# A change to a kernel

A Trainium2 kernel in Tile. Each change is traced through the code before it is run; then its result is given, and at the end why.

## The inputs

From the reference program:

~~~python
D_MODEL = 1024
BATCH = 1
SEQ = 256
DEPTH = 1
GLA_HEADS = 4
GLA_DK = D_MODEL // 2
GLA_DV = D_MODEL
GLA_DKH = GLA_DK // GLA_HEADS
GLA_DVH = GLA_DV // GLA_HEADS
GATE_RANK = 16
GATE_TAU = 16.0
CHUNK = 64
CONV_DIM = D_MODEL
CONV_WIDTH = 3
IN_SIZES = (GLA_DK, GLA_DK, GLA_DV, GATE_RANK, GLA_DV, CONV_DIM, CONV_DIM, CONV_DIM, D_MODEL, D_MODEL)
IN_COLS = sum(IN_SIZES)
IN_SPLITS = tuple(int(s) for s in np.cumsum(IN_SIZES)[:-1])
N_GROUPS = 8
EXPERTS_PER_GROUP = 8
N_EXPERTS = N_GROUPS * EXPERTS_PER_GROUP
TOP_K = 2
D_EXPERT = D_MODEL // 2
MOE_BLOCK = 256
EPS = 1e-6
kernel_name = "hybrid_gla_shortconv_hiermoe_adaln"
_drawn_inputs = setup_inputs
def setup_inputs(seed: int = 0) -> dict:
    key = jax.random.key(seed)
    ks = jax.random.split(key, 24)
    D, L = D_MODEL, DEPTH
    def nrm(k, shape, scale):
        return jax.random.normal(k, shape, jnp.float32) * scale
    return {
        "x": nrm(ks[0], (BATCH, SEQ, D), 1.0),
        "c": nrm(ks[1], (BATCH, D), 1.0),
        "mod_w": nrm(ks[2], (L, D, 6 * D), 0.5 * D ** -0.5),
        "mod_b": nrm(ks[3], (L, 6 * D), 0.02),
        "norm1_g": 1.0 + nrm(ks[4], (L, D), 0.02),
        "w_in": nrm(ks[5], (L, D, IN_COLS), D ** -0.5),
        "gate_w2": nrm(ks[6], (L, GATE_RANK, GLA_DK), GATE_RANK ** -0.5),
        "gate_b": nrm(ks[7], (L, GLA_DK), 0.1),
        "gla_norm_g": 1.0 + nrm(ks[8], (L, GLA_DV), 0.02),
        "conv_w": nrm(ks[9], (L, CONV_WIDTH, CONV_DIM), CONV_WIDTH ** -0.5),
        "w_gla_out": nrm(ks[10], (L, GLA_DV, D), GLA_DV ** -0.5),
        "w_conv_out": nrm(ks[11], (L, CONV_DIM, D), CONV_DIM ** -0.5),
        "w_out": nrm(ks[12], (L, D, D), D ** -0.5),
        "norm2_g": 1.0 + nrm(ks[13], (L, D), 0.02),
        "router_group_w": nrm(ks[14], (L, D, N_GROUPS), D ** -0.5),
        "router_group_b": nrm(ks[15], (L, N_GROUPS), 0.01),
        "router_expert_w": nrm(ks[16], (L, D, N_EXPERTS), D ** -0.5),
        "router_expert_b": nrm(ks[17], (L, N_EXPERTS), 0.01),
        "expert_w1": nrm(ks[18], (L, N_EXPERTS, D, D_EXPERT), D ** -0.5),
        "expert_w3": nrm(ks[19], (L, N_EXPERTS, D, D_EXPERT), D ** -0.5),
        "expert_w2": nrm(ks[20], (L, N_EXPERTS, D_EXPERT, D), D_EXPERT ** -0.5),
        "final_norm_g": 1.0 + nrm(ks[21], (D,), 0.02),
    }
def setup_inputs(seed=0):
    import zlib
    import numpy as np
    out = dict(_drawn_inputs(seed))
    spreads = {}
    factors = {'norm1_g': 5.977,
     'gate_w2': 3.72,
     'gate_b': 8.0,
     'gla_norm_g': 64.0,
     'norm2_g': 24.999,
     'router_group_b': 64.0,
     'router_expert_b': 64.0,
     'final_norm_g': 7.704}
    for name, (base, spread) in spreads.items():
        noise = np.random.default_rng([zlib.crc32(name.encode()), seed]).standard_normal(out[name].shape)
        drawn = base * np.exp(spread * noise) if base else spread * noise
        out[name] = __import__('jax').numpy.asarray(drawn.astype(out[name].dtype))
    for name, factor in factors.items():
        out[name] = (out[name] * factor).astype(out[name].dtype)
    return out
~~~

## The kernel

This version passes the check below. Parts that the changes do not touch are left out, as marked.

~~~python
from contextlib import ExitStack
import concourse.bass as bass
import concourse.tile as tile
from concourse import mybir
from concourse._compat import with_exitstack
F32 = mybir.dt.float32
F32R = mybir.dt.float32r
BF = mybir.dt.bfloat16
I32 = mybir.dt.int32
U32 = mybir.dt.uint32
AF = mybir.ActivationFunctionType
OP = mybir.AluOpType
AX = mybir.AxisListType
D = 1024
KT = 8
TOK = 256
TT = 2
H = 4
NE = 64
CAP = 32
EPG = 4
NGRP = NE // EPG
NU = 12
NOV = 15
EPS = 1e-6
CB, CN1, CN2, CGG, CCW, CGB, NCOL = 0, 48, 56, 64, 72, 96, 100
class Stream:
    def __init__(self, nc, pool, ring, blocks, units):
        self.nc, self.pool, self.ring, self.blocks, self.units = nc, pool, ring, blocks, units
        self.nb, self.at, self.left = 0, {}, [0] * (ring.shape[1] // 4)
        self.tiles, self.tags, self.n = {}, {}, 0
    def bfree(self, i):
        if self.nb < len(self.blocks):
            key, src = self.blocks[self.nb]
            self.nb += 1
            self.at[key] = i
            self.nc.sync.dma_start(self.ring[:, i], src)
            return
        self.left[i // 4] += 1
        if self.left[i // 4] == 4:
            self.free(i // 4)
    def block(self, *key):
        return self.ring[:, self.at[key]]
    def bdone(self, *key):
        self.bfree(self.at.pop(key))
    def slot(self, tag):
        if isinstance(tag, int):
            return self.ring[:, 4 * tag:4 * tag + 4].rearrange("p a b -> p (a b)")
        return self.pool.tile([128, 4096], F32, name="unit", tag=tag)
    def free(self, tag):
        if self.n == len(self.units):
            return
        key, pieces = self.units[self.n]
        self.n += 1
        t = self.slot(tag)
        self.tiles[key], self.tags[key] = t, tag
        for dst, src in pieces:
            self.nc.sync.dma_start(dst(t), src)
    def done(self, key, keep=False):
        tag = self.tags.pop(key)
        del self.tiles[key]
        if not keep:
            self.free(tag)
        return tag
@with_exitstack
def trunk_kernel(ctx: ExitStack, tc: tile.TileContext, xT: bass.AP, c: bass.AP, modw: bass.AP,
# ... lines 67 to 69 left out
    V, S, T, G = nc.vector, nc.scalar, nc.tensor, nc.gpsimd
    sm = ctx.enter_context(tc.tile_pool(name="sm", bufs=1))
    big = ctx.enter_context(tc.tile_pool(name="big", bufs=1))
    pm = ctx.enter_context(tc.tile_pool(name="pm", bufs=1, space=bass.MemoryType.PSUM))
    pz_cm = tc.tile_pool(name="pz", bufs=1, space=bass.MemoryType.PSUM)
    pz = pz_cm.__enter__()
    ctx.enter_context(tc.manual_schedule())
    rot = {"m": 0, "z": 0}
    mring = [0, 1]
    def mt(*shape):
        i = mring[rot["m"] % len(mring)]
        rot["m"] += 1
        return pm.tile([128, *(shape or (512,))], F32, name="m", tag=f"M{i}")
    def zt(*shape):
        i = rot["z"] % 4
        rot["z"] += 1
        return pz.tile([128, *(shape or (2, TOK))], F32, name="z", tag=f"Z{i}")
    def bcast_rows(ap, n):
        return bass.AP(tensor=ap.tensor, offset=ap.offset, ap=[[0, 128], [1, n]])
    def fl(t):
        return t.rearrange("p a b -> p (a b)")
    worder = ["v0", "v1", "q", "k", "r0", "r1", "c0", "c1", "h0", "h1", "b0", "b1",
              "a0", "a1", "g0", "g1", "A0", "A1", "C0", "C1", "O0", "O1"]
    wpos = {n: i for i, n in enumerate(worder)}
    items = [("vA", "v0", i) for i in range(4)] + [("qA", "q", 0), ("qA", "q", 1)]
    items += [("vB", "v1", i) for i in range(4)] + [("qB", "q", 2), ("qB", "q", 3)]
    for n in worder[3:]:
        items += [(n[0], n, i) for i in range(4)]
    mods = [10, 11, 12, 13, 14, *range(21, 33), 40, 42, 43, 45, 46, 47, 48, 49, 50, 51, 53, 54, 55, 56, 58]
    assert len(mods) == 32
    mod_at = {b: (4 + n // 4, n % 4) for n, b in enumerate(mods)}
    blocks = []
    for j in range(len(items) + 3):
        if j < len(items):
            kind, n, i = items[j]
            if kind[0] == "v":
                o = 2 * (kind == "vB")
                blocks += [(("m", o, i), modw[o, :, 1024 * i:1024 * i + 1024]),
                           (("m", o + 1, i), modw[o + 1, :, 1024 * i:1024 * i + 1024])]
            blocks.append((("w", n, i), win[wpos[n], :, 1024 * i:1024 * i + 1024]))
        if j - 3 in mod_at:
            m, i = mod_at[j - 3]
            blocks.append((("m", m, i), modw[m, :, 1024 * i:1024 * i + 1024]))
    units = []
    last = NGRP - 1
    for g in range(NGRP):
        for u in range(NU):
            if g < last or u < KT:
                units.append((("e", g, u), [(lambda t: t, ew[g, u])]))
                continue
            hh, fp = (u - KT) // 2, (u - KT) % 2
            pieces = []
            for i in range(2):
                f = KT + 2 * fp + i
                src = ew[g, f].rearrange("p (j d) -> p j d", j=EPG)[:, :, 512 * hh:512 * hh + 512]
                pieces.append((lambda t, i=i: t[:, 2048 * i:2048 * i + 2048].rearrange("p (j d) -> p j d", j=EPG),
                               src))
            units.append((("e", g, u), pieces))
    ring = big.tile([128, 16, 1024], F32, name="ring", tag="R")
    st = Stream(nc, big, ring, blocks, units)
    def unit(*u):
        return st.tiles[u].rearrange("p (b k) -> p b k", b=4)
    xt = big.tile([128, 4, 1024], F32, name="xt", tag="T5")
    cB, scr = xt[:, 2], xt[:, 3]
    xres = xt[:, 0:2].rearrange("p a (k t) -> p (a k) t", t=TOK)
    for i in range(2):
        nc.sync.dma_start(xres[:, 4 * i:4 * i + 4], xT[:, 4 * i:4 * i + 4])
    nc.sync.dma_start(cB, bcast_rows(c, D))
    colt = sm.tile([128, NCOL], F32, name="colt")
    S.dma_start(colt, cols)
    e11 = big.tile([128, 4096], F32, name="e11", tag="T11")
    smask = e11[:, 0:1024]
# ... lines 142 to 145 left out
    gt2 = sm.tile([128, 1024], F32, name="gt")
    wrt = gt2[:, 0:576].rearrange("p (k e) -> p k e", k=KT)
    rbt = gt2[:, 576:648]
    for i in range(16):
        st.bfree(i)
    G.iota(jp, pattern=[[1, 128]], base=0, channel_multiplier=-1)
    onesf = sm.tile([128, 128], F32, name="onesf")
    V.memset(onesf, 1.0)
    epsc = sm.tile([128, 1], F32, name="epsc")
    V.memset(epsc, EPS)
    onec = onesf[:, 0:1]
    ident = sm.tile([128, 128], F32, name="ident")
    V.tensor_scalar(ident, jp, 0.0, None, op0=OP.is_equal)
    cmask = sm.tile([128, 128], I32, name="cmask")
    V.tensor_scalar(cmask, jp, 0.0, None, op0=OP.is_ge)
    V.memset(cmask[0:64, 64:128], 0)
    tri = sm.tile([128, 128], BF, name="tri")
    V.tensor_scalar(tri, jp, 0.0, None, op0=OP.is_gt)
    onesb = sm.tile([128, 128], BF, name="onesb")
    V.memset(onesb, 1.0)
    io = sm.tile([128, 128], F32, name="io")
    G.iota(io, pattern=[[1, 128]], base=0, channel_multiplier=0, allow_small_or_imprecise_dtypes=True)
    iog = sm.tile([128, NGRP + 4], F32, name="iog")
# ... lines 169 to 172 left out
    P1 = sm.tile([128, 2, TT, 128], F32, name="P1")
# ... lines 174 to 176 left out
    scr2 = sm.tile([128, 256], F32, name="scr2")
    modc = sm.tile([128, 48], F32, name="modc")
    dum = sm.tile([128, 1], F32, name="dum")
    def mod_blk(i, b):
        V.scalar_tensor_tensor(scr, st.block("m", i, b), 1.0, cB, op0=OP.mult, op1=OP.mult,
                               accum_out=modc[:, 4 * i + b:4 * i + b + 1])
        st.bdone("m", i, b)
    def mod_add(i):
        s = slice(4 * i, 4 * i + 4)
        V.tensor_add(modc[:, s], modc[:, s], colt[:, CB + 4 * i:CB + 4 * i + 4])
    tmp = big.tile([128, 2, KT, TOK], F32, name="tmp", tag="T8")
    xnt, hf = tmp[:, 0], tmp[:, 1]
    A1 = sm.tile([128, KT], F32, name="A1")
    hhl = big.tile([128, 2, KT, TOK], F32R, name="hhl", tag="T4")
    hl = (hhl[:, 0], hhl[:, 1])
    b1 = sm.tile([128, KT], F32, name="b1")
    def xnorm(k):
        V.tensor_mul(xnt[:, k], xres[:, k], rstd1)
    def h_mod(k):
        i, b = k // 4, k % 4
        if k > 0:
            mod_blk(2 * i, b)
            mod_blk(2 * i + 1, b)
        S.activation(A1[:, k:k + 1], modc[:, 8 * i + b:8 * i + b + 1], AF.Identity,
                     scale=colt[:, CN1 + k:CN1 + k + 1], bias=b1[:, k:k + 1])
        sh = modc[:, 8 * i + 4 + b:8 * i + 5 + b]
        S.activation(sh, sh, AF.Identity, bias=colt[:, CB + 8 * i + 4 + b:CB + 8 * i + 5 + b])
        S.activation(hf[:, k], xnt[:, k], AF.Identity, scale=A1[:, k:k + 1], bias=sh)
        S.copy(hl[0][:, k], hf[:, k])
    def h_lo(k):
        V.tensor_sub(hl[1][:, k], hf[:, k], hl[0][:, k].bitcast(F32))
    V.tensor_mul(xnt[:, 0:4], xres[:, 0:4], xres[:, 0:4])
    S.activation(xnt[:, 4:8], xres[:, 4:8], AF.Square)
    S.activation(cB, cB, AF.Silu)
    S.activation(dum, epsc, AF.Sqrt)
    for n in (4, 2, 1):
        V.tensor_add(xnt[:, 0:n], xnt[:, 0:n], xnt[:, n:2 * n])
    ps = mt(2, 256)
    for tt in range(TT):
        T.matmul(ps[:, tt, 0:1], xnt[:, 0, 128 * tt:128 * tt + 128], onec, start=True, stop=True)
    rc = sm.tile([128, TT], F32, name="rc")
    S.activation(rc, ps[:, :, 0], AF.Sqrt, bias=epsc, scale=1.0 / D)
    for i in range(2):
        V.tensor_scalar(b1[:, 4 * i:4 * i + 4], colt[:, CB + 8 * i:CB + 8 * i + 4], 1.0, None, op0=OP.add)
    V.tensor_mul(b1, b1, colt[:, CN1:CN1 + 8])
    mod_blk(0, 0)
    V.reciprocal(rc, rc)
    pr1 = mt()
    for tt in range(TT):
        T.transpose(pr1[:, 128 * tt:128 * tt + 128], rc[:, tt:tt + 1].to_broadcast([128, 128]), ident)
    rstd1 = pr1[:, :TOK]
    mod_blk(1, 0)
    xnorm(0)
    P = {}
    for b, (kind, n, i) in enumerate(items):
        P.setdefault(n if kind[0] not in "vq" else kind, b)
    sp = {}
    def split_h(b):
        if b >= len(items):
            return
        kind, n, i = items[b]
        if b % 2 == 0:
            sp[b // 2] = big.tile([128, 2, 2, 1024], F32R, name="sp", tag=f"T{6 + b // 2 % 2}")
        S.copy(sp[b // 2][:, b % 2, 0], st.block("w", n, i))
    def split_l(b):
        if b >= len(items):
            return
        kind, n, i = items[b]
        t = sp[b // 2][:, b % 2]
        V.tensor_sub(t[:, 1], st.block("w", n, i), t[:, 0].bitcast(F32))
        st.bdone("w", n, i)
    PASSES = ((0, 0), (0, 1), (1, 0))
    def mm_blk(b, ps, rhs, k0=0, k1=KT, clear=True):
        t = sp[b // 2][:, b % 2].rearrange("p s (k m) -> p s k m", k=KT)
        for k in range(k0, k1):
            for n, (ws, rs) in enumerate(PASSES):
                T.matmul(ps, t[:, ws, k], rhs[rs][:, k], start=(clear and k == 0 and n == 0),
                         stop=(k == KT - 1 and n == 2), skip_group_check=True)
    def mm_q(b, kind, i, pq):
        t = sp[b // 2][:, b % 2].rearrange("p s (j k m) -> p s j k m", j=2, k=4)
        for j in range(2):
            for k in range(4):
                for n, (ws, rs) in enumerate(PASSES):
                    T.matmul(pq[i % 2][:, j], t[:, ws, j, k], hl[rs][:, k + 4 * (i // 2)],
                             start=(kind == "qA" and j == 0 and k == 0 and n == 0),
                             stop=(kind == "qB" and j == 1 and k == 3 and n == 2), skip_group_check=True)
    def mm_v(b, kk, pv):
        t = sp[b // 2][:, b % 2]
        for tt in range(TT):
            for n, (ws, rs) in enumerate(PASSES):
                for hh in range(2):
                    T.matmul(pv[tt][hh], hl[rs][:, kk, 128 * tt:128 * tt + 128],
                             t[:, ws, 512 * hh:512 * hh + 512],
                             start=(kk == 0 and n == 0), stop=(kk == 7 and n == 2))
    def prep(b):
        kind, n, i = items[b]
        k = 4 * (kind == "vB") + i
        if kind[0] == "v":
            h_mod(k)
        if b > 0:
            split_l(b - 1)
        split_h(b)
        if kind[0] == "v":
            if k < KT - 1:
                xnorm(k + 1)
            h_lo(k)
    def small_loads():
        S.dma_start(wgt, wgd)
        S.dma_start(gw2t, gw2)
    def late_loads():
        S.dma_start(wrt, wr)
        S.dma_start(rbt, bcast_rows(rb, 72))
    L = {}
    ga = big.tile([128, 4, H, TOK], F32, name="ga", tag="T9")
    gb = big.tile([128, 4, H, TOK], F32, name="gb", tag="T10")
    la, bb, eb, enb = (ga[:, i] for i in range(4))
    ekb, qt, kt_, ks = (gb[:, i] for i in range(4))
    decay = sm.tile([128, H, 4], F32, name="decay")
    b4 = bb.rearrange("p h (c t) -> p (h c) t", t=64)
    def gate0():
        ps = mt()
        for k in range(KT):
            j = k % 4
            T.matmul(ps[32 * j:32 * j + 32, :TOK], wgt[:, k], hf[:, k], start=(k < 4), stop=(k >= 4))
        L["pg"] = ps
    def gate0b():
        S.copy(gdt, L["pg"][:, :TOK])
    def gate1(i):
        ps = mt(2, TOK)
        for j in range(2):
            h = 2 * i + j
            T.matmul(ps[:, j], gw2t[:, 128 * h:128 * h + 128], gdt, start=True, stop=True)
        L["pg", i] = ps
    def gate1b():
        for h in range(H):
            S.activation(la[:, h], L["pg", h // 2][:, h % 2], AF.Identity, bias=colt[:, CGB + h:CGB + h + 1])
    def gate2():
        S.activation(bb, la, AF.Abs)
        S.activation(bb, bb, AF.Exp, scale=-1.0)
    def gate3():
        S.activation(bb, bb, AF.Ln, bias=onec)
    def gate4():
        V.scalar_tensor_tensor(la, la, 0.0, bb, op0=OP.min, op1=OP.subtract)
        V.tensor_tensor_scan(fl(bb), smask, fl(la), 0.0, op0=OP.mult, op1=OP.add)
    def gate5():
        S.activation(eb, bb, AF.Exp, scale=1.0 / 16)
    def gate6():
        V.tensor_sub(ekb.rearrange("p h (c t) -> p (h c) t", t=64),
                     b4[:, :, 63:64].to_broadcast([128, 16, 64]), b4)
        S.activation(enb, bb, AF.Exp, scale=-1.0 / 16)
    def gate7():
        V.tensor_copy(decay, eb.rearrange("p h (c t) -> p h c t", t=64)[:, :, :, 63])
        S.activation(ekb, ekb, AF.Exp, scale=1.0 / 16)
    def gla_setup():
        g2 = big.tile([128, 4, 1024], F32, name="gc", tag="T11")
        L["kst"] = g2[:, 0].rearrange("p (t d) -> p t d", t=2)
        L["at"] = g2[:, 1].rearrange("p (t h i) -> p t h i", t=2, h=H)
        for ch, i in ((1, 2), (2, 3), (3, 0)):
            L["S", ch] = g2[:, i].rearrange("p (h d) -> p h d", h=H)
        G.memset(g2[:, 1], 0.0)
    def gla_kst():
        L["pk"] = []
        for tt in range(TT):
            ps = mt(H, 128)
            for h in range(H):
                T.transpose(ps[:, h], ks[:, h, 128 * tt:128 * tt + 128], ident)
            L["pk"].append(ps)
    def gla_kst2():
        for tt in range(TT):
            S.copy(L["kst"][:, tt], fl(L["pk"][tt]))
    def gla_attn():
        L["pa"] = []
        for tt in range(TT):
            s = slice(128 * tt, 128 * tt + 128)
            ps = mt(H, 128)
            for h in range(H):
                T.matmul(ps[:, h], kt_[:, h, s], qt[:, h, s], start=True, stop=True)
            L["pa"].append(ps)
    def gla_attn2(tt):
        V.copy_predicated(L["at"][:, tt], cmask[:, None, :].to_broadcast([128, H, 128]), L["pa"][tt])
    def gla_state(ch):
        tt, r = ch // 2, slice(64 * (ch % 2), 64 * (ch % 2) + 64)
        L["ps"] = []
        for hp in range(2):
            ps = mt(2, 256)
            for j in range(2):
                h = 2 * hp + j
                T.matmul(ps[:, j], L["kst"][r, tt, 128 * h:128 * h + 128],
                         L["v"][r, tt, 256 * h:256 * h + 256], start=True, stop=True)
            L["ps"].append(ps)
    def gla_state2(ch):
        new = L["S", ch + 1]
        for h in range(H):
            if ch == 0:
                S.copy(new[:, h], L["ps"][h // 2][:, h % 2])
            else:
                V.scalar_tensor_tensor(new[:, h], L["S", ch][:, h], decay[:, h, ch:ch + 1],
                                       L["ps"][h // 2][:, h % 2], op0=OP.mult, op1=OP.add)
    def gla_o(h):
        ps = mt(2, TOK)
        vt = L["v"]
        for a in range(2):
            f = 256 * h + 128 * a
            for tt in range(TT):
                s = slice(128 * tt, 128 * tt + 128)
                T.matmul(ps[:, a, s], vt[:, tt, f:f + 128], L["at"][:, tt, h],
                         start=(a == 0 and tt == 0), stop=False, skip_group_check=True)
            for ch in range(1, 4):
                s = slice(64 * ch, 64 * ch + 64)
                T.matmul(ps[:, a, s], L["S", ch][:, h, 128 * a:128 * a + 128], qt[:, h, s],
                         start=False, stop=(a == 1 and ch == 3), skip_group_check=True)
        L["po", h] = ps
    def gla_o2(h):
        S.copy(L["o"][:, 2 * h:2 * h + 2], L["po", h])
        S.activation(L["osq"][:, 2 * h:2 * h + 2], L["po", h], AF.Square)
    def gla_ss():
        ps = mt()
        for a in range(2):
            for h in range(H):
                T.matmul(ps[32 * h:32 * h + 32, :TOK], onesf[:, :32], L["osq"][:, 2 * h + a],
                         start=(a == 0), stop=(a == 1))
        L["pr"] = ps
    def gla_ss2():
        S.activation(scr2, L["pr"][:, :TOK], AF.Sqrt, bias=epsc, scale=1.0 / 256)
    def gla_ss3():
        V.reciprocal(scr2, scr2)
    def gla_ss4():
        L["rso"] = []
        for h in range(H):
            if h % 2 == 0:
                L["rso"].append(mt(2, TOK))
            T.matmul(L["rso"][h // 2][:, h % 2], P1[:, h // 2, h % 2], scr2, start=True, stop=True)
    def o_norm(h):
        oT = L["o"]
        o = oT[:, 2 * h:2 * h + 2]
        V.tensor_mul(o, o, L["rso"][h // 2][:, h % 2:h % 2 + 1].to_broadcast([128, 2, TOK]))
        for k in (2 * h, 2 * h + 1):
            V.scalar_tensor_tensor(oT[:, k], oT[:, k], colt[:, CGG + k:CGG + k + 1], L["sr"][:, k],
                                   op0=OP.mult, op1=OP.mult)
    def put_h(dst, x, s):
        S.copy(dst[:, 0, s], x)
    def put_l(dst, x, s):
        V.tensor_sub(dst[:, 1, s], x, dst[:, 0, s].bitcast(F32))
    def o_split(h, f):
        if f is put_h and h == 0:
            L["ohl"] = big.tile([128, 2, KT, TOK], F32R, name="ohl", tag="T10")
        f(L["ohl"], L["o"][:, 2 * h:2 * h + 2], slice(2 * h, 2 * h + 2))
    def conv_tap0(s):
        for k in range(s.start, s.stop):
            S.activation(L["cu"][:, 1, k], L["cu"][:, 0, k], AF.Identity, scale=colt[:, CCW + 16 + k:CCW + 17 + k])
    def conv_taps(s):
        for k in range(s.start, s.stop):
            u, t = L["cu"][:, 0, k], L["cu"][:, 1, k]
            for j in (1, 0):
                d = 2 - j
                V.scalar_tensor_tensor(t[:, d:], u[:, :TOK - d], colt[:, CCW + 8 * j + k:CCW + 8 * j + k + 1],
                                       t[:, d:], op0=OP.mult, op1=OP.add)
    todo = {}
    def at(i, f, *a):
        todo.setdefault(i, []).append((f, a))
    def pre(i, f, *a):
        todo.setdefault((i, "pre"), []).append((f, a))
    at(1, small_loads)
    at(10, late_loads)
    at(10, gate0)
    pre(11, gate0b)
    at(12, gate1, 0)
    at(12, gate1, 1)
    pre(13, gate1b)
    pre(13, gate2)
    pre(14, gate3)
    pre(15, gate4)
    at(15, gate5)
    pre(16, gate6)
    pre(16, gate7)
    r = P["r0"] + 2
    pre(r, gla_setup)
    pre(r + 1, gla_kst)
    pre(r + 1, gla_attn)
    pre(r + 2, gla_kst2)
    pre(r + 2, gla_attn2, 0)
    pre(r + 3, gla_attn2, 1)
    pre(r + 4, gla_state, 0)
    pre(r + 5, gla_state2, 0)
    pre(r + 5, gla_state, 1)
    pre(r + 6, gla_state2, 1)
    pre(r + 6, gla_state, 2)
    pre(r + 7, gla_state2, 2)
    pre(r + 8, gla_o, 0)
    pre(r + 8, gla_o, 1)
    pre(r + 9, gla_o2, 0)
    pre(r + 9, gla_o2, 1)
    pre(r + 9, gla_o, 2)
    pre(r + 9, gla_o, 3)
    pre(r + 10, gla_o2, 2)
    at(r + 10, gla_o2, 3)
    pre(r + 12, gla_ss)
    pre(r + 13, gla_ss2)
    pre(r + 14, gla_ss3)
    pre(r + 15, gla_ss4)
    for h in range(H):
        at(r + 15 + 2 * h, o_norm, h)
        at(r + 21 + 2 * h, o_split, h, put_h)
        at(r + 22 + 2 * h, o_split, h, put_l)
    for b, (m, i) in mod_at.items():
        at(b, mod_blk, m, i)
        if i == 3:
            at(b, mod_add, m)
    A2 = sm.tile([128, KT], F32, name="A2")
    B2 = modc[:, 24:32]
    rconst = sm.tile([128, 72], F32, name="rconst")
    ssq = sm.tile([128, TT, 4], F32, name="ssq")
    r8 = xt[:, 2:4].rearrange("p a b -> p (a b)")
    def pre_router():
        V.scalar_tensor_tensor(A2, modc[:, 32:40], 1.0, colt[:, CN2:CN2 + 8], op0=OP.add, op1=OP.mult)
        ps = mt()
        for k in range(KT):
            T.matmul(ps[:, :72], B2[:, k:k + 1].to_broadcast([128, 128]), wrt[:, k],
                     start=(k == 0), stop=(k == KT - 1))
        V.tensor_add(rconst, ps[:, :72], rbt)
        V.tensor_mul(wrt, wrt, A2[:, :, None].to_broadcast([128, KT, 72]))
        S.activation(dum, epsc, AF.Sqrt)
    at(74, pre_router)
    def x1_stats(q):
        pt = mt(TT, 2, 128)
        for j in range(2):
            for tt in range(TT):
                s = slice(128 * tt, 128 * tt + 128)
                k = 2 * q + j
                T.matmul(L["pl"][:, tt, :72], xres[:, k, s], wrt[:, k], start=(k == 0 and tt == 0),
                         stop=(k == 7), skip_group_check=True)
                T.transpose(pt[:, tt, j], xres[:, k, s], ident)
        for tt in range(TT):
            S.activation(scr2, fl(pt[:, tt]), AF.Square, accum_out=ssq[:, tt, q:q + 1])
        acc4 = L["acc"].rearrange("p t (q d) -> p t q d", q=4)
        S.copy(acc4[:, :, q], pt.rearrange("p t j d -> p t (j d)"))
    pv = [[zt(512) for _ in range(2)] for _ in range(TT)]
    pq = [pm.tile([128, 2, TOK], F32, name="m", tag=f"M{2 + i}") for i in range(2)]
    ps = None
    def conv_setup():
        L["cu"] = big.tile([128, 2, KT, TOK], F32, name="cu", tag="T11")
    def c_evac(s, ps):
        S.copy(L["cu"][:, 0, s], ps)
    def q_evac():
        for j in range(2):
            V.scalar_tensor_tensor(qt[:, 2 * j:2 * j + 2], pq[j], 128.0 ** -0.5, eb[:, 2 * j:2 * j + 2],
                                   op0=OP.mult, op1=OP.mult)
        mring[:] = [0, 1, 2, 3]
        rot["m"] = 0
    def k_evac(s, ps):
        V.tensor_mul(ks[:, s], ps, ekb[:, s])
        V.tensor_mul(kt_[:, s], ps, enb[:, s])
    def evac(b, kind, n, i, ps):
        half = int(n[1:] or 0)
        q = 2 * half + i // 2
        s = slice(2 * q, 2 * q + 2)
        if kind == "vB" and i == 3:
            t = big.tile([128, 2, 2048], F32, name="vo", tag="T8")
            L["v"] = t[:, 0].rearrange("p (t d) -> p t d", t=2)
            L["o"] = t[:, 1].rearrange("p (k t) -> p k t", k=KT)
            for tt in range(TT):
                for hh in range(2):
                    S.copy(L["v"][:, tt, 512 * hh:512 * hh + 512], pv[tt][hh])
        elif kind == "qB" and i == 3:
            at(b + 4, q_evac)
        if i % 2 == 0:
            return
        if kind == "k":
            pre(17, k_evac, s, ps)
        elif kind == "r":
            if q == 0:
                t = big.tile([128, 2, KT, TOK], F32, name="so", tag="T9")
                L["sr"], L["osq"] = t[:, 0], t[:, 1]
            S.activation(L["sr"][:, s], ps, AF.Silu)
        elif kind == "c":
            if q == 0:
                pre(b + 5, conv_setup)
            pre(b + 5, c_evac, s, ps)
        elif kind == "h":
            V.tensor_mul(L["cu"][:, 0, s], L["cu"][:, 0, s], ps)
            at(b + 1, conv_tap0, s)
            at(b + 2, conv_taps, s)
        elif kind == "b":
            if q == 0:
                L["chl"] = big.tile([128, 2, KT, TOK], F32R, name="chl", tag="T9")
            x = L["cu"][:, 1, s]
            V.tensor_mul(x, x, ps)
            at(b + 1, put_h, L["chl"], x, s)
            at(b + 2, put_l, L["chl"], x, s)
            if q == 3:
                at(b + 2, st.free, "T11")
        elif kind in "ag":
            if kind == "a" and q == 0:
                L["sg"] = big.tile([128, 2, KT, TOK], F32, name="sg", tag="T8")
            S.activation(L["sg"][:, 0 if kind == "a" else 1, s], ps, AF.Sigmoid)
        elif kind == "A":
            V.tensor_mul(L["sg"][:, 0, s], L["sg"][:, 0, s], ps)
            if q == 3:
                st.free("T10")
        elif kind == "C":
            if q == 0:
                L["yhl"] = big.tile([128, 2, KT, TOK], F32R, name="yhl", tag="T4")
            y, t = L["sg"][:, 0, s], L["sg"][:, 1, s]
            V.tensor_mul(t, t, ps)
            V.tensor_add(y, y, t)
            put_h(L["yhl"], y, s)
            if q < 3:
                at(b + 1, put_l, L["yhl"], y, s)
            else:
                put_l(L["yhl"], y, s)
                at(b + 2, o_setup)
        elif kind == "O":
            for k in range(2 * q, 2 * q + 2):
                V.scalar_tensor_tensor(xres[:, k], ps[:, k % 2], modc[:, 16 + k:17 + k], xres[:, k],
                                       op0=OP.mult, op1=OP.add)
            at(b + 1, x1_stats, q)
    def o_setup():
        st.free("T9")
        wk = big.tile([128, 2, TT, D], F32, name="wk", tag="T8")
        L["acc"], L["h2"] = wk[:, 0], wk[:, 1]
        L["pl"] = mt(2, 128)
        mring.remove((rot["m"] - 1) % 4)
        rot["m"] = 0
    def run(b):
        for f, a in todo.pop(b, []):
            f(*a)
# ... lines 603 to 606 left out
    for b, (kind, n, i) in enumerate(items):
        if i % 2 == 0 and kind[0] not in "vq":
            ps = zt()
        early = items[min(b + 3, nb - 1)][0][0] in "vq"
        if b + 2 < nb and items[b + 2][1] == "q" and not early:
            split_l(b + 2)
        if early:
            prep(b + 3)
        else:
            split_h(b + 3)
        if pend:
# ... lines 618 to 622 left out
        if kind[0] == "v":
            mm_v(b, 4 * (kind == "vB") + i, pv)
        elif kind[0] == "q":
            mm_q(b, kind, i, pq)
        else:
            rhs = {"A": "ohl", "C": "chl", "O": "yhl"}.get(kind)
            rhs = hl if rhs is None else (L[rhs][:, 0], L[rhs][:, 1])
            if n == "O0" and i == 0:
                mm_blk(b, ps[:, 0], rhs, 0, 6)
                mm_blk(b + 1, ps[:, 1], rhs, 0, 6, clear=False)
                mm_blk(b, ps[:, 0], rhs, 6, 8)
            elif n == "O0" and i == 1:
                mm_blk(b, ps[:, 1], rhs, 6, 8)
            else:
                mm_blk(b, ps[:, i % 2], rhs)
        pend = (kind, n, i, ps)
    for t in ("T6", "T7", "T4"):
        st.free(t)
    run(nb)
    evac(nb, *pend)
# ... lines 643 to 645 left out
    rs = sm.tile([128, 4], F32, name="rs")
    pl = L["pl"]
    V.tensor_reduce(rs[:, 2:4], ssq, axis=AX.X, op=OP.add)
    S.activation(rs[:, 0:2], rs[:, 2:4], AF.Sqrt, bias=epsc, scale=1.0 / D)
    V.reciprocal(rs[:, 0:2], rs[:, 0:2])
    o = [0]
    def scratch(*shape):
        n = 1
        for d in shape:
            n *= d
        t = r8[:, o[0]:o[0] + n]
        o[0] += n
        assert o[0] <= 2048
        if len(shape) == 2:
            t = t.rearrange("p (a b) -> p a b", a=shape[0])
        return t
# ... lines 662 to 666 left out
    OO = scratch(4, 64).rearrange("p (t k) e -> p t k e", t=2)
# ... lines 668 to 675 left out
    osum = sm.tile([128, 2, 64], BF, name="osum")
    rank = sm.tile([128, 2, 2], F32, name="rank")
    dst = sm.tile([128, 2, 2], F32, name="dst")
    dov = sm.tile([128, 2, 2], F32, name="dov")
    wt = sm.tile([128, 2, 2], F32, name="wt")
    dg = sm.tile([128, 4, NGRP], F32, name="dg")
    dgo = sm.tile([128, 4, 4], F32, name="dgo")
    ebi = sm.tile([128, 3, 16], I32, name="ebi")
    for tt in range(TT):
        V.scalar_tensor_tensor(lg[:, tt], pl[:, tt, :72], rs[:, tt:tt + 1], rconst, op0=OP.mult, op1=OP.add)
    for tt in range(TT):
        V.max(gm[:, tt], lg[:, tt, :8])
        V.max_index(gi[:, tt], gm[:, tt], lg[:, tt, :8])
    V.tensor_copy(gif, gi[:, :, 0])
    for tt in range(TT):
        S.activation(h2[:, tt], acc[:, tt], AF.Copy, scale=rs[:, tt:tt + 1])
    V.tensor_tensor(oh8, io[:, None, :8].to_broadcast([128, 2, 8]), gif[:, :, None].to_broadcast([128, 2, 8]),
                    op=OP.is_equal)
    V.tensor_mul(pr.rearrange("p t (g e) -> p t g e", g=8), lg[:, :, 8:72].rearrange("p t (g e) -> p t g e", g=8),
                 oh8[:, :, :, None].to_broadcast([128, 2, 8, 8]))
    V.tensor_reduce(el, pr.rearrange("p t (g e) -> p t e g", g=8), axis=AX.X, op=OP.add)
    for tt in range(TT):
        V.max(em[:, tt], el[:, tt])
        V.max_index(ei[:, tt], em[:, tt], el[:, tt])
    V.tensor_copy(eid, ei[:, :, 0:2])
    V.scalar_tensor_tensor(eid, gif[:, :, None].to_broadcast([128, 2, 2]), 8.0, eid, op0=OP.mult, op1=OP.add)
    V.tensor_tensor(OO, io[:, None, None, :64].to_broadcast([128, 2, 2, 64]),
                    eid[:, :, :, None].to_broadcast([128, 2, 2, 64]), op=OP.is_equal)
    V.tensor_add(osum, O1, O2)
    V.tensor_scalar(dst, eid, float(CAP), None, op0=OP.mult)
# ... lines 706 to 710 left out
    T.matmul(pc[:, 2], onesb, osum[:, 1], start=False, stop=True)
    S.copy(cnt, pc[:, 2])
    V.tensor_mul(prr, pc[:, 0:2, None, :].to_broadcast([128, 2, 2, 64]), OO)
    V.tensor_reduce(rank, prr, axis=AX.X, op=OP.add)
    V.tensor_scalar(big8, rank, float(CAP), 8192.0, op0=OP.is_ge, op1=OP.mult)
    V.tensor_add(dst, dst, rank)
# ... lines 717 to 720 left out
    pa = ctx.enter_context(tc.tile_pool(name="pa", bufs=2, space=bass.MemoryType.PSUM))
    mring[:] = [(mring[0] + i) % 4 for i in range(4)]
    rot["m"] = 0
    def weights():
        V.tensor_scalar(nm[:, :, 0], gm[:, :, 0], -1.0, None, op0=OP.mult)
        V.tensor_scalar(nm[:, :, 1], em[:, :, 0], -1.0, None, op0=OP.mult)
        for tt in range(TT):
            S.activation(ex[:, tt], lg[:, tt, :8], AF.Exp, bias=nm[:, tt, 0:1], accum_out=zz[:, tt, 0:1])
            S.activation(ex[:, tt], el[:, tt], AF.Exp, bias=nm[:, tt, 1:2], accum_out=zz[:, tt, 1:2])
            S.activation(pw[:, tt], em[:, tt, 0:2], AF.Exp, bias=nm[:, tt, 1:2])
        V.reciprocal(zz, zz)
        for tt in range(TT):
# ... lines 733 to 735 left out
        for tt in range(TT):
            V.tensor_scalar(wt[:, tt], pw[:, tt], rs[:, 2 + tt:3 + tt], zz[:, tt, 0:1], op0=OP.mult, op1=OP.mult)
    def overflow_tables():
        V.tensor_scalar(xb, cnt, float(CAP), None, op0=OP.is_gt)
        for m in range(2, 8):
            V.scalar_tensor_tensor(xb, cnt, float(CAP * m), xb, op0=OP.is_gt, op1=OP.add)
        V.tensor_tensor_scan(incl, onesf[:, :64], xb, 0.0, op0=OP.mult, op1=OP.add)
        V.tensor_sub(excl, incl, xb)
        for k, ot in enumerate((O1, O2)):
            for tt in range(TT):
                V.scalar_tensor_tensor(pr[:, tt], excl, 1.0, ot[:, tt], op0=OP.mult, op1=OP.mult,
                                       accum_out=ovs[:, tt, k:k + 1])
        V.scalar_tensor_tensor(dov, ovs, float(CAP), rank, op0=OP.mult, op1=OP.add)
        V.tensor_scalar(big8, rank, float(CAP), 8192.0, op0=OP.is_lt, op1=OP.mult)
        V.scalar_tensor_tensor(dov, dov, -float(CAP), big8, op0=OP.add, op1=OP.add)
        V.tensor_sub(dgo, dov.rearrange("p t k -> p (t k)")[:, :, None].to_broadcast([128, 4, 4]),
                     iog[:, None, 0:4].to_broadcast([128, 4, 4]))
# ... lines 753 to 756 left out
        ef = fl(pr)[:, 0:NOV]
        V.tensor_reduce(ef, cmp, axis=AX.X, op=OP.add)
        V.tensor_scalar(ebi[:, 0, :NOV], ef, float(NE - 1), None, op0=OP.min)
        V.tensor_scalar(ebi[:, 1, :NOV], ebi[:, 0, :NOV], 2, None, op0=OP.arith_shift_right)
        V.tensor_scalar(ebi[:, 2, :NOV], ebi[:, 0, :NOV], 3, None, op0=OP.bitwise_and)
        V.tensor_copy(ebi[:, 0, 15:16], incl[:, 63:64])
    Pm = sm.tile([128, TT, 128], F32, name="Pm")
    gt, gT = gt2[:, 0:512], gt2[:, 512:1024].rearrange("p (f s) -> p f s", f=4)
    X = {}
    def slots(key, d, i):
        for k in range(2):
            for tt in range(TT):
                V.tensor_scalar(P1[:, k, tt], io, d[:, 2 * tt + k, i:i + 1], None, op0=OP.is_equal)
        V.tensor_add(Pm, P1[:, 0], P1[:, 1])
    def gather(key, i):
        xg = X["xg"][i % 2]
        for hh in range(2):
            ps = mt(4, 128)
            for k in range(4):
                for tt in range(TT):
                    f = 512 * hh + 128 * k
                    T.matmul(ps[:, k], h2[:, tt, f:f + 128], Pm[:, tt], start=(tt == 0), stop=(tt == 1))
            for k in range(4):
                kk = 4 * hh + k
                if k % 2 == 0:
                    S.activation(xg[:, kk], ps[:, k], AF.Identity, bias=B2[:, kk:kk + 1], scale=A2[:, kk:kk + 1])
                else:
                    V.tensor_scalar(xg[:, kk], ps[:, k], A2[:, kk:kk + 1], B2[:, kk:kk + 1],
                                    op0=OP.mult, op1=OP.add)
        X[key] = xg
    def slot_weights(key):
        for tt in range(TT):
            V.tensor_scalar(P1[:, 1, tt], P1[:, 1, tt], wt[:, tt, 1:2], None, op0=OP.mult)
            V.scalar_tensor_tensor(P1[:, 0, tt], P1[:, 0, tt], wt[:, tt, 0:1], P1[:, 1, tt],
                                   op0=OP.mult, op1=OP.add)
        ps = mt(TT, 128)
        for tt in range(TT):
            T.transpose(ps[:, tt], P1[:, 0, tt], ident)
        pwt = sm.tile([128, TT, 128], F32, name="pwt", bufs=2)
        S.copy(pwt, ps)
        X["w", key] = pwt
    def tile_mm(ps, lhsT, w, first, last):
        for hh in range(2):
            for j in range(EPG):
                T.matmul(ps[32 * j:32 * j + 32, 512 * hh:512 * hh + 512], lhsT[:, 32 * j:32 * j + 32],
                         w[:, j, 512 * hh:512 * hh + 512], start=first, stop=last)
    def l1_unit(ps, key, u, w):
        tile_mm(ps, X[key][:, u], w, u == 0, u == KT - 1)
    def act(ps):
        S.activation(gt, ps[:, 0:512], AF.Silu)
        V.tensor_mul(gt, gt, ps[:, 512:1024])
        p = mt(4, 128)
        for f in range(4):
            T.transpose(p[:, f], gt[:, 128 * f:128 * f + 128], ident)
        S.copy(gT, p)
    def l2_unit(ps, f, w):
        tile_mm(ps, gT[:, f], w, f == 0, f == 3)
    def evac_y(ps, hs=(0, 1)):
        s = slice(512 * hs[0], 512 * hs[-1] + 512)
        V.tensor_mul(X["y"][:, s], ps[:, s], X["g2r"][:, s])
    def combine(key, hs=(0, 1)):
        pwt = X["w", key]
        for hh in hs:
            for tt in range(TT):
                s = slice(512 * hh, 512 * hh + 512)
                ps = mt()
                T.matmul(ps, pwt[:, tt], X["y"][:, s], start=True, stop=True)
                V.tensor_add(acc[:, tt, s], acc[:, tt, s], ps)
# ... lines 825 to 828 left out
    def after_start():
        weights()
        overflow_tables()
        S.activation(dum, epsc, AF.Silu)
    def after_start2():
        slot_weights(0)
        for hh in range(2):
            p = mt(4, 128)
            for k in range(4):
                cc = 40 + 4 * hh + k
                T.transpose(p[:, k], modc[:, cc:cc + 1].to_broadcast([128, 128]), ident)
            S.copy(X["g2r"][:, 512 * hh:512 * hh + 512], fl(p))
    def overflow(tag):
        n = nc.values_load(ebi[0:1, 0, 15:16], min_val=0, max_val=NOV)
        rows = ew.rearrange("g u p (j d) -> (g u p) j d", j=EPG)
        with tc.If(n > 0):
            for og in range(4):
                with tc.If(n > 4 * og):
# ... lines 847 to 852 left out
                    def load(u):
                        t = st.slot(tag).rearrange("p (j d) -> p j d", j=EPG)
                        for j in range(EPG):
                            hi, lo = regs[min(j, nb - 1)]
                            nc.sync.dma_start(t[:, j:j + 1], rows[bass.ds(hi * (NU * 128) + u * 128, 128),
                                                                 bass.ds(lo, 1)])
                        return t
# ... lines 860 to 862 left out
                    ps = pa.tile([128, D], F32, name="a")
# ... lines 864 to 866 left out
                    ps = pa.tile([128, D], F32, name="a")
# ... lines 868 to 871 left out
    OVG = NGRP - 3
    fgr = h2[:, 0]
    sq = h2[:, 1]
    for g in range(NGRP):
# ... lines 876 to 883 left out
        ps = pa.tile([128, D], F32, name="a")
# ... lines 885 to 900 left out
        ps = pa.tile([128, D], F32, name="a")
# ... lines 902 to 908 left out
    for hh in range(2):
# ... lines 910 to 922 left out
    for tt in range(TT):
# ... lines 924 to 929 left out
_INS = ["xT", "c", "modw", "cols", "win", "wgd", "gw2", "wr", "rb", "fg", "ew"]
def layouts(inp):
    import numpy as np
    a = {k: np.asarray(v) for k, v in inp.items()}
    def col(v):
        return v.reshape(-1, 128).T
    def fm(w):
        return w.reshape(KT, 128, 4, 128).transpose(1, 2, 0, 3).reshape(128, 4096)
    units = [(1, 0), (0, 0), (1, 1), (0, 1)] + [(ch, i) for ch in (2, 3, 4, 5) for i in range(2)]
    mw = a["mod_w"][0].reshape(D, 6, 2, 4, 128).transpose(1, 2, 4, 3, 0)
    mods = [mw[u].reshape(128, 4096) for u in units]
# ... lines 941 to 958 left out
    return {
# ... lines 960 to 963 left out
        "gw2": np.tile(np.pad(a["gate_w2"][0], ((0, 16), (0, 0))), (4, 1)),
# ... lines 965 to 968 left out
def kernel(**inputs):
# ... lines 970 to 974 left out
    for name, a in layouts(inputs).items():
        a = np.ascontiguousarray(a)
        arrays[f"in_{name}_dram"] = a
        args[name] = nc.dram_tensor(f"in_{name}_dram", a.shape, mybir.dt.from_np(a.dtype), kind="ExternalInput").ap()
    res = nc.dram_tensor("out_0_dram", (TOK, D), F32, kind="ExternalOutput").ap()
# ... lines 980 to 984 left out
~~~

## The check

Each version is built for the chip and then run in the instruction-level simulator with its race detector on. The run must end, and the outputs must be finite and agree with the reference within bounds. A version can fail by a data race, a semaphore race, a deadlock, NaN or inf, wrong values, a read of memory that it has not written, or a refusal by the build. The simulator fills memory that was never written with NaN and refuses most reads of bytes that still belong to an earlier tile. Tile gives a tile its slot at its first write; tiles of one tag take their slots in the order in which the code first writes them, while other ready work may be reordered; a deadlock over slots is found when the kernel is built.

## Change 1, to the kernel above

~~~diff
--- before.py
+++ after.py
@@ -95,7 +95,7 @@
     items += [("vB", "v1", i) for i in range(4)] + [("qB", "q", 2), ("qB", "q", 3)]
     for n in worder[3:]:
         items += [(n[0], n, i) for i in range(4)]
-    mods = [10, 11, 12, 13, 14, *range(21, 33), 40, 42, 43, 45, 46, 47, 48, 49, 50, 51, 53, 54, 55, 56, 58]
+    mods = [*range(21, 23), *range(27, 34), *range(46, 64), 64, 65, 66, 67, 68]
     assert len(mods) == 32
     mod_at = {b: (4 + n // 4, n % 4) for n, b in enumerate(mods)}
     blocks = []
@@ -307,25 +307,30 @@
             h = 2 * i + j
             T.matmul(ps[:, j], gw2t[:, 128 * h:128 * h + 128], gdt, start=True, stop=True)
         L["pg", i] = ps
-    def gate1b():
+    def gate_abs():
         for h in range(H):
-            S.activation(la[:, h], L["pg", h // 2][:, h % 2], AF.Identity, bias=colt[:, CGB + h:CGB + h + 1])
+            V.tensor_scalar(bb[:, h], L["pg", h // 2][:, h % 2], colt[:, CGB + h:CGB + h + 1], 0.0,
+                            op0=OP.add, op1=OP.abs_max)
+    def gate_min():
+        for h in range(H):
+            V.tensor_scalar(la[:, h], L["pg", h // 2][:, h % 2], colt[:, CGB + h:CGB + h + 1], 0.0,
+                            op0=OP.add, op1=OP.min)
     def gate2():
-        S.activation(bb, la, AF.Abs)
         S.activation(bb, bb, AF.Exp, scale=-1.0)
     def gate3():
         S.activation(bb, bb, AF.Ln, bias=onec)
     def gate4():
-        V.scalar_tensor_tensor(la, la, 0.0, bb, op0=OP.min, op1=OP.subtract)
+        V.tensor_sub(la, la, bb)
         V.tensor_tensor_scan(fl(bb), smask, fl(la), 0.0, op0=OP.mult, op1=OP.add)
     def gate5():
         S.activation(eb, bb, AF.Exp, scale=1.0 / 16)
     def gate6():
         V.tensor_sub(ekb.rearrange("p h (c t) -> p (h c) t", t=64),
                      b4[:, :, 63:64].to_broadcast([128, 16, 64]), b4)
-        S.activation(enb, bb, AF.Exp, scale=-1.0 / 16)
     def gate7():
         V.tensor_copy(decay, eb.rearrange("p h (c t) -> p h c t", t=64)[:, :, :, 63])
+    def gate8():
+        S.activation(enb, bb, AF.Exp, scale=-1.0 / 16)
         S.activation(ekb, ekb, AF.Exp, scale=1.0 / 16)
     def gla_setup():
         g2 = big.tile([128, 4, 1024], F32, name="gc", tag="T11")
@@ -442,42 +447,46 @@
     pre(11, gate0b)
     at(12, gate1, 0)
     at(12, gate1, 1)
-    pre(13, gate1b)
-    pre(13, gate2)
-    pre(14, gate3)
-    pre(15, gate4)
-    at(15, gate5)
-    pre(16, gate6)
-    pre(16, gate7)
-    r = P["r0"] + 2
-    pre(r, gla_setup)
-    pre(r + 1, gla_kst)
-    pre(r + 1, gla_attn)
-    pre(r + 2, gla_kst2)
-    pre(r + 2, gla_attn2, 0)
-    pre(r + 3, gla_attn2, 1)
-    pre(r + 4, gla_state, 0)
-    pre(r + 5, gla_state2, 0)
-    pre(r + 5, gla_state, 1)
-    pre(r + 6, gla_state2, 1)
-    pre(r + 6, gla_state, 2)
-    pre(r + 7, gla_state2, 2)
-    pre(r + 8, gla_o, 0)
-    pre(r + 8, gla_o, 1)
-    pre(r + 9, gla_o2, 0)
-    pre(r + 9, gla_o2, 1)
-    pre(r + 9, gla_o, 2)
-    pre(r + 9, gla_o, 3)
-    pre(r + 10, gla_o2, 2)
-    at(r + 10, gla_o2, 3)
-    pre(r + 12, gla_ss)
-    pre(r + 13, gla_ss2)
-    pre(r + 14, gla_ss3)
-    pre(r + 15, gla_ss4)
+    pre(13, gate_abs)
+    pre(14, gate2)
+    pre(14, gate_min)
+    pre(15, gate3)
+    at(16, gate4)
+    at(17, gate5)
+    at(17, gate6)
+    pre(18, gate7)
+    pre(18, gate8)
+    at(19, lambda: k_evac(0))
+    at(20, lambda: q_evac())
+    at(20, lambda: k_evac(1))
+    at(20, gla_setup)
+    at(21, gla_kst)
+    pre(22, gla_kst2)
+    at(22, gla_attn)
+    pre(23, gla_attn2, 0)
+    pre(24, gla_attn2, 1)
+    at(24, gla_state, 0)
+    pre(25, gla_state2, 0)
+    at(25, gla_state, 1)
+    pre(26, gla_state2, 1)
+    at(26, gla_state, 2)
+    pre(27, gla_state2, 2)
+    at(29, gla_o, 0)
+    at(29, gla_o, 1)
+    pre(30, gla_o2, 0)
+    pre(30, gla_o2, 1)
+    at(30, gla_o, 2)
+    at(30, gla_o, 3)
+    pre(31, gla_o2, 2)
+    pre(31, gla_o2, 3)
+    at(33, gla_ss)
+    pre(34, gla_ss2)
+    at(35, gla_ss3)
+    at(37, gla_ss4)
     for h in range(H):
-        at(r + 15 + 2 * h, o_norm, h)
-        at(r + 21 + 2 * h, o_split, h, put_h)
-        at(r + 22 + 2 * h, o_split, h, put_l)
+        at(39 + 2 * h, o_norm, h)
+        at(42 + 2 * h, o_split, h, put_h)
+        at(43 + 2 * h, o_split, h, put_l)
     for b, (m, i) in mod_at.items():
         at(b, mod_blk, m, i)
         if i == 3:
@@ -523,9 +532,15 @@
                                    op0=OP.mult, op1=OP.mult)
         mring[:] = [0, 1, 2, 3]
         rot["m"] = 0
-    def k_evac(s, ps):
-        V.tensor_mul(ks[:, s], ps, ekb[:, s])
-        V.tensor_mul(kt_[:, s], ps, enb[:, s])
+    def k_evac(j):
+        s = slice(2 * j, 2 * j + 2)
+        V.tensor_mul(ks[:, s], L["pk", j], ekb[:, s])
+        V.tensor_mul(kt_[:, s], L["pk", j], enb[:, s])
+    def r_evac(q, ps):
+        if q == 0:
+            t = big.tile([128, 2, KT, TOK], F32, name="so", tag="T9")
+            L["sr"], L["osq"] = t[:, 0], t[:, 1]
+        S.activation(L["sr"][:, 2 * q:2 * q + 2], ps, AF.Silu)
     def evac(b, kind, n, i, ps):
         half = int(n[1:] or 0)
         q = 2 * half + i // 2
@@ -536,22 +551,17 @@
             L["o"] = t[:, 1].rearrange("p (k t) -> p k t", k=KT)
             for tt in range(TT):
                 for hh in range(2):
-                    S.copy(L["v"][:, tt, 512 * hh:512 * hh + 512], pv[tt][hh])
-        elif kind == "qB" and i == 3:
-            at(b + 4, q_evac)
+                    (V.tensor_copy if tt else S.copy)(L["v"][:, tt, 512 * hh:512 * hh + 512], pv[tt][hh])
         if i % 2 == 0:
             return
         if kind == "k":
-            pre(17, k_evac, s, ps)
+            L["pk", q] = ps
         elif kind == "r":
-            if q == 0:
-                t = big.tile([128, 2, KT, TOK], F32, name="so", tag="T9")
-                L["sr"], L["osq"] = t[:, 0], t[:, 1]
-            S.activation(L["sr"][:, s], ps, AF.Silu)
+            pre(b + 5, r_evac, q, ps)
         elif kind == "c":
             if q == 0:
-                pre(b + 5, conv_setup)
-            pre(b + 5, c_evac, s, ps)
+                pre(b + 4, conv_setup)
+            pre(b + 4, c_evac, s, ps)
         elif kind == "h":
             V.tensor_mul(L["cu"][:, 0, s], L["cu"][:, 0, s], ps)
             at(b + 1, conv_tap0, s)
~~~

### Trace

Step 1. The hunks, in order.
- `mods`: a new list of positions for the 32 modulation blocks (ring slots, `scr`, `modc`).
- Gate helpers: `gate1b` becomes `gate_abs` and `gate_min`, on VectorE, from PSUM into `bb` and `la` (tag T9). `gate4` becomes a plain subtraction, and `enb` and `ekb` exponentials move to `gate8`.
- Schedule table: gates, GLA steps, `o_norm` and `o_split` get fixed positions (tags T8 to T11, banks M0 to M3).
- `k_evac(j)` and `r_evac(q, ps)`: both evacuations are delayed (Z banks, T9).
- `evac`: the `v` copies are split between two engines, `k` stores `L["pk", q]`, `r` goes to `pre(b + 5)`, `c` goes to `pre(b + 4)` (T11).

Step 2. Item numbers: v and q take 0 to 11, k 12-15, r 16-23, c 24-31, h 32-39, b 40-47, a 48-55, g 56-63, A 64-71, C 72-79, O 80-87. `pend` is set at the end of an iteration and the tail calls `evac(nb, *pend)`, so item n is evacuated with b = n + 1. The lines around the call in the loop (603-606, 618-622) are left out. The tail and the old `at(b + 4, q_evac)` agree with this reading.

Step 3. `mods`: 2 + 7 + 18 + 5 = 32, so the assert holds. Blocks for m = 4 and 5 end at 32, before the O items read `modc[:, 16 + k]`. m = 6 to 9 end at 60, before `at(74, pre_router)`. m = 11 ends at 68. Stream entries are placed three items ahead. The last 16 blocks are still w72 to w87, since mod 68 joins at j = 71. The ring is served in use order.

Step 4. Gate arithmetic: `op0=OP.add, op1=OP.abs_max` with 0.0 gives |x + b| in `bb`, and `gate_min` gives min(x + b, 0) in `la`. `bb` then becomes exp(-|.|) at pre 14 and ln(1 + .) at pre 15, and at 16 `V.tensor_sub(la, la, bb)` gives the log-sigmoid that the old fused form gave. Each new instruction has one PSUM tensor, plus a pointer scalar from SBUF. The Trainium skill's PSUM page limits a VectorE instruction to one PSUM tensor input and says pointer scalars do not count, so the operands are legal. Both PSUM tiles (M1 and M0, from `gate1` at 12) live through pre 14, as nothing takes a bank before 21.

Step 5. Are the gate results ready for their readers? `eb` is written at 17, `ekb` at 17 and pre 18, `enb` at pre 18. Outside the gate helpers, the readers are `k_evac(0)` at 19 and `q_evac` and `k_evac(1)` at 20. The names resolve, since the lambdas look up `k_evac` and `q_evac` at call time, and `L["pk", 0]` is a different key from `L["pk"]`. Writers precede readers.

Step 6. Z banks. `zt` rotates over four tags, one per two items. The k tile of items 12-13 is next taken at 20 and read at 19; that of 14-15 is taken at 22 and read at 20. The r tiles: item 17 gives b = 18 and `pre(23)`, with reuse at 24; item 23 gives pre 29, with reuse at 30. The c tiles: item 25 gives pre 30, with reuse at 32; item 31 gives pre 36, with reuse at 38. Every reader is ahead of the reuse.

Step 7. M banks: `pq` holds M2 and M3 until `q_evac` at 20, which opens all four. Then kst takes M0, M1 (21), attn M2, M3 (22), state(0) M0, M1 (24), state(1) M2, M3 (25), state(2) M0, M1 (26), `gla_o` 0 and 1 M2, M3 (29), `gla_o` 2 and 3 M0, M1 (30), ss M2 (33), ss4 M3 and M0 (37). Each previous tile is read before its bank returns, and `rso` is still undisturbed at 74.

Step 8. Tag T11, first handover. `smask` is last read by `gate4` at 16, and `gla_setup` with its `G.memset` is at 20. Second handover: `gc` holds `at` and `S`, which `gla_o(2)` and `gla_o(3)` read through `at(30, ...)`. `cu` is first written by `c_evac` in `pre(30)`, formerly `pre(31)` against `gla_o` in `pre(27)`. Does the pre list run before the plain list of one number? The names and old spacing suggest so, but the lines that pop it are left out. If it does, the new tile's first write stands in the code before the old tile's last readers. This is a likely slot fault, though not proved from the printed lines.

Step 9. Tag T9. `ga` is last read at 20 by `q_evac`; `so` is first written at pre 23. Then who reads `so` last? `o_norm(h)` reads `L["sr"][:, k]`, now at `at(39 + 2 * h, ...)`: 39, 41, 43, 45. The old positions were 33, 35, 37, 39.
The successor on T9 is `chl`: item 41 (kind b, i = 1, q = 0) is evacuated at b = 42. It makes `L["chl"]` with tag T9 and registers `at(b + 1, put_h, L["chl"], x, s)`, position 43. That `S.copy` is the first write of `chl`.
`o_norm(3)` at 45 still reads `sr` rows 6 and 7 of `so`. T9 has one buffer, so `chl` cannot have its slot until `o_norm(3)` has finished.

Step 10. Can later work slip past and resolve it? At 44, `put_l` is a VectorE subtraction that reads `dst[:, 0, s]` of `chl`, hence waits for the ScalarE copy. The context runs under `tc.manual_schedule()`, and that subtraction is ahead of `o_norm(3)` on VectorE, whose queue the Trainium skill's PSUM page calls strict FIFO. So the copy waits for the release of `so`, the release for `o_norm(3)`, `o_norm(3)` for `put_l` at 44, and `put_l` for the copy. The ring is closed, and it does not depend on where pre lists run.

Step 11. Remaining tags. T10: `gb` is last read by `gla_o` at 30, and `ohl` is first written at 42. T8: `o_split` ends at 49, and `sg` is first written in the evacuation at b = 50. The `vo` copies, split over ScalarE and VectorE, write disjoint columns. Neither adds a fault.

Step 12. Weighing. The T9 cycle between `o_norm(3)` at 45 and `chl` at 43-44 is present on every schedule of the printed order. The T11 overlap at 30 would be met earlier and is of the same kind. The numbers that would come out are right in form, so wrong values are unlikely. The forecast is a slot deadlock, found at the build.

Verdict before the run: it deadlocks (chance of passing: 4 in 100).

### Result

The version deadlocked.

~~~text
DeadlockException: Deadlock detected!
Tile chl_1558 (needed by I-1600, InstTensorCopy from kernel.py::422) is waiting for a slot of tag 'T9' of pool 'big' (bufs=1); all of that tag's slots are held by so_870.
If the tiles on a line above must be live at the same time, raise bufs= for their tag or give some of them another tag.
  line 990, in kernel: with tile.TileContext(nc) as tc:
~~~

## Trying a fix

Steps 9 and 10 found this fault: `chl_1558` is the tile first written by the `put_h` at 43, and `so_870`, holding the only slot of `T9`, is still owed to `o_norm(3)` at 45. Closing the `o_norm` spacing ends those reads at 42.

~~~diff
--- before.py
+++ after.py
@@ -485,5 +485,5 @@
     at(37, gla_ss4)
     for h in range(H):
-        at(39 + 2 * h, o_norm, h)
+        at(39 + h, o_norm, h)
         at(42 + 2 * h, o_split, h, put_h)
         at(43 + 2 * h, o_split, h, put_l)
~~~

The four `o_norm` calls fall at 39, 40, 41 and 42, after `gla_ss4` at 37 and before the first `chl` write at 43. Each still precedes its `o_split` at 42, 44, 46 or 48. `rso` still keeps its banks at 74. The T11 overlap at 30 should only make ScalarE wait for TensorE, whose `gla_o` matmuls need nothing from `cu`. Left-out lines and a fault hidden further on remain the risk. Chance of passing: 87 in 100.

The patched version was refused by the build.

~~~text
DOES NOT COMPILE: (TensorScalarPtr: I-538)Source Kernel "kernel:"File "kernel.py",line 312 [INTERNAL_ERROR] [NCC_IXCG864] ISA check failed
 6# 0x000056203EB4259B in bin/walrus_driver
[cut]
~~~

### A second try, on top of the first

The slot deadlock is gone, and an instruction refused by the back end, which it hid, now shows. The message is an ISA check failure on `TensorScalarPtr: I-538`, `kernel.py` line 312. Counting from the hunk at 307, line 312 is the `V.tensor_scalar` of `gate_abs`, brought in by the change. Two things in it occur in no printed instruction of the passing kernel: `OP.abs_max`, the likely fault, and a pointer scalar beside an immediate, which `gate_min` shares. The message does not say which. This repair is to yield the same values on VectorE without either. A pointer add alone writes y = x + b into `la`; min(-y, y) = -|y| goes to `bb`, so `gate2` drops its -1.0 scale; `gate_min` then clamps `la`.

~~~diff
--- before.py
+++ after.py
@@ -310,12 +310,11 @@
     def gate_abs():
         for h in range(H):
-            V.tensor_scalar(bb[:, h], L["pg", h // 2][:, h % 2], colt[:, CGB + h:CGB + h + 1], 0.0,
-                            op0=OP.add, op1=OP.abs_max)
+            V.tensor_scalar(la[:, h], L["pg", h // 2][:, h % 2], colt[:, CGB + h:CGB + h + 1], None,
+                            op0=OP.add)
+        V.scalar_tensor_tensor(bb, la, -1.0, la, op0=OP.mult, op1=OP.min)
     def gate_min():
-        for h in range(H):
-            V.tensor_scalar(la[:, h], L["pg", h // 2][:, h % 2], colt[:, CGB + h:CGB + h + 1], 0.0,
-                            op0=OP.add, op1=OP.min)
+        V.tensor_scalar(la, la, 0.0, None, op0=OP.min)
     def gate2():
-        S.activation(bb, bb, AF.Exp, scale=-1.0)
+        S.activation(bb, bb, AF.Exp)
     def gate3():
         S.activation(bb, bb, AF.Ln, bias=onec)
~~~

Each replacement uses a form close to one already printed: one pointer scalar with `None`, a `scalar_tensor_tensor` with an immediate, and one immediate with `None`. Negation and minimum round nothing, so `gate4` receives the same operands. `la` is read at 13 before it is clamped at 14, and the PSUM tiles are released earlier. No space is added. The risk is that another refusal, or a fault seen only in the simulator, stood behind this one. Chance of passing: 87 in 100.

The patched version passed the check.

The build accepts the patched version and it passes the check; it was not run on a chip. The patch cures both faults. It gives up the two-item spacing of `o_norm` and lets `gate_min` depend on `gate_abs`. The second try is wrong that both things occur "in no printed instruction": `bias=epsc, scale=1.0 / D` pairs a pointer with an immediate on ScalarE.

## Why change 1 failed

The deciding rule is that a one-slot tag is not given out before the last accessor of its tile. It fits the message, which shows the slot still held; the check's text says only that a tile takes its slot at its first write. Such a wait alone is no deadlock; here the `put_l` at 44, ahead of `o_norm(3)` on VectorE, needs `chl` and closes the cycle. Before the change `o_norm(3)` stood at 39, ahead of the same b lines. The second fault has another rule: operands in allowed memories do not make an instruction legal, since the back end also runs an ISA check on it. The message does not say which part of the instruction that check refused.

On a chip. The build stops while the instructions are being ordered, so no program exists and nothing reaches a chip.

The trace in hindsight. Steps 9 and 10 decided the first fault, with the right pair and cycle. Step 4 tested where the operands of the new gate instructions lie, but not whether the back end takes the instruction, and so missed the second fault. Step 8 is false in "This is a likely slot fault", and step 12 in "is of the same kind". The later readers `gla_o(2)` and `gla_o(3)` are TensorE work with no printed dependence on the `c_evac` copy, so it would only wait. The patched version keeps both placements. Step 9 is false in "last read at 20 by `q_evac`": `k_evac(1)`, registered after it at 20, reads `enb`, also part of `ga`. Steps 2 and 8 leaned on left-out lines; the order of pre and plain lists stays open.

To carry over. When a consumer is moved later in a hand-ordered schedule, compare its last read of a single-slot tile with the first write of the tag's next tile. Where they overlap, check whether an instruction queued ahead of that read depends on the new tile, since that dependence closes the cycle. Check each new instruction's operations and scalars too, since a deadlock can hide a refusal.
